# A change to a kernel

A Trainium2 kernel in Tile. Each change is traced through the code before it is run; then its result is given, and at the end why.

## The inputs

From the reference program:

~~~python
D_MODEL = 1024
BATCH = 1
SEQ = 256
DEPTH = 2
CHUNK = 64
N_MIXERS = 2
D_FF = 2816
S5_WIDTH = D_MODEL
S5_GROUP_CH = 16
S5_GROUPS = S5_WIDTH // S5_GROUP_CH
S5_STATE = 64
DT_MIN = 0.001
DT_MAX = 0.1
GMLP_BLOCK = 128
GMLP_WIDTH = D_MODEL
GMLP_HEADS = 8
GMLP_HEAD_CH = GMLP_WIDTH // GMLP_HEADS
DN_ALPHA = (2.0 * DEPTH) ** 0.25
DN_BETA = (8.0 * DEPTH) ** -0.25
LN_EPS = 1e-5
N_S5_LAYERS = (DEPTH + 1) // 2
N_GMLP_LAYERS = DEPTH // 2
kernel_name = "hybrid_s5_gmlp_macaron_deepnorm"
~~~

The reference program's inputs, by name, type and shape:

~~~text
x: float32 [1, 256, 1024]
ln_g: float32 [2, 3, 1024]
ln_b: float32 [2, 3, 1024]
ffn_w_in: float32 [2, 2, 1024, 5632]
ffn_w_out: float32 [2, 2, 2816, 1024]
s5_w_in: float32 [1, 1024, 1024]
s5_a_re: float32 [1, 64, 64]
s5_a_im: float32 [1, 64, 64]
s5_log_dt: float32 [1, 64]
s5_b_re: float32 [1, 64, 64, 16]
s5_b_im: float32 [1, 64, 64, 16]
s5_c_re: float32 [1, 64, 16, 64]
s5_c_im: float32 [1, 64, 16, 64]
s5_d: float32 [1, 1024]
s5_w_glu: float32 [1, 1024, 1024]
s5_b_glu: float32 [1, 1024]
s5_w_out: float32 [1, 1024, 1024]
g_w_in: float32 [1, 1024, 2048]
g_b_in: float32 [1, 2048]
g_ln_g: float32 [1, 1024]
g_ln_b: float32 [1, 1024]
g_w_s: float32 [1, 8, 128, 128]
g_b_s: float32 [1, 8, 128]
g_w_out: float32 [1, 1024, 1024]
~~~

## The kernel

This version passes the check below.

~~~python
import math
from contextlib import ExitStack
import concourse.bass as bass
import concourse.tile as tile
from concourse import mybir
from concourse.masks import make_identity
from concourse._compat import with_exitstack
F32 = mybir.dt.float32
F32R = mybir.dt.float32r
I32 = mybir.dt.int32
AF = mybir.ActivationFunctionType
ALU = mybir.AluOpType
PSUM = bass.MemoryType.PSUM
P = 128
D = 1024
KD = D // P
SEQ = 256
DFF = 2816
FC = 256
NCH = DFF // FC
ALPHA = math.sqrt(2.0)
EPS = 1e-5
HEADS = 8
PAIRS = 32
CT = 8
T = 4
NS = SEQ // T
TWO_PI = (6.28125, 0.0019350051879882812, 3.019916050561733e-07)
LN2 = (0.693359375, -2.12194440e-4)
ROUND = 1.5 * 2.0 ** 23
SUB = 2048
SUBS = (("ffn", 0, 0), ("s5", 0, 1), ("ffn", 0, 2), ("ffn", 1, 0), ("gmlp", 1, 1), ("ffn", 1, 2))
N_SPLIT = 5
N_RAW = 3
N_Q = 6
N_SMALL = 18
class Stream:
    def __init__(self, nc, raw_pool, split_pool):
        self.nc, self.raw_pool, self.split_pool = nc, raw_pool, split_pool
        self.specs, self.raws, self.parts = [], {}, {}
        self.n_loaded = self.n_split = self.n_done = 0
        self.background = []
        self.limit = None
    def add(self, *parts):
        self.specs.append(parts)
        return len(self.specs) - 1
    def load(self):
        i = self.n_loaded
        raw = self.raw_pool.tile([P, SUB], F32, tag="raw", name=f"raw{i}")
        for dst, src in self.specs[i]:
            self.nc.sync.dma_start(out=dst(raw), in_=src)
        self.raws[i] = raw
        self.n_loaded += 1
    def next_block(self):
        i = self.n_split
        if i == self.n_loaded:
            self.load()
        raw = self.raws.pop(i)
        hi = self.split_pool.tile([P, SUB], F32R, tag="hi", name=f"hi{i}")
        lo = self.split_pool.tile([P, SUB], F32R, tag="lo", name=f"lo{i}")
        self.parts[i] = (hi, lo)
        self.n_split += 1
        return raw, hi, lo
    def split(self, pieces=1, eng=None):
        nc = self.nc
        eng = eng or [nc.vector]
        raw, hi, lo = self.next_block()
        w = SUB // pieces
        for p in range(pieces):
            s = slice(p * w, (p + 1) * w)
            nc.scalar.copy(hi[:, s], raw[:, s])
            eng[p % len(eng)].tensor_tensor(lo[:, s], raw[:, s], hi[:, s].bitcast(F32), op=ALU.subtract)
    def split_slowly(self):
        nc = self.nc
        raw, hi, lo = self.next_block()
        nc.scalar.copy(hi, raw)
        def rest(s):
            nc.vector.tensor_tensor(lo[:, s], raw[:, s], hi[:, s].bitcast(F32), op=ALU.subtract)
        return [lambda s=slice(p, p + SUB // 2): rest(s) for p in (0, SUB // 2)]
    def fill(self):
        end = len(self.specs) if self.limit is None else self.limit
        while self.n_loaded < end and self.n_loaded - self.n_split < N_RAW:
            self.load()
    def tick(self, n=1, pieces=1, eng=None):
        while n and self.n_split < len(self.specs) and self.n_split - self.n_done < N_SPLIT:
            self.split(pieces, eng)
            self.fill()
            n -= 1
        if self.background:
            self.background.pop(0)()
    def get(self, i):
        while self.n_split <= i:
            assert self.n_split - self.n_done < N_SPLIT
            self.tick()
        return self.parts[i]
    def done(self, i):
        self.parts.pop(i)
        self.n_done += 1
@with_exitstack
def hybrid(ctx: ExitStack, tc: tile.TileContext, a: dict, out: bass.AP, subs=SUBS):
    nc = tc.nc
    pool = lambda name, bufs, **kw: ctx.enter_context(tc.tile_pool(name=name, bufs=bufs, **kw))
    const = pool("const", 1)
    raw_p = pool("raw", N_RAW)
    split_p = pool("split", N_SPLIT)
    xt_p = pool("xt", 1)
    g_p = pool("g", 2)
    gt_p = pool("gt", 7)
    ln_p = pool("ln", 1)
    st_p = pool("st", 2)
    mm_p = pool("mm", 4, space=PSUM)
    acc_p = pool("acc", 4, space=PSUM)
    ident = const.tile([P, P], F32, name="ident")
    make_identity(nc, ident)
    zero = const.tile([P, P], F32R, name="zero")
    nc.gpsimd.memset(zero.bitcast(F32), 0.0)
    mhalf = const.tile([P, 1], F32, name="mhalf")
    nc.gpsimd.memset(mhalf, -0.5)
    h = [const.tile([P, D], F32, name=f"h{t}") for t in range(2)]
    xt = xt_p.tile([P, 2, 2, KD, P], F32R, name="xt")
    xth, xtl = ([xt[:, t, j] for t in range(2)] for j in range(2))
    ws = Stream(nc, raw_p, split_p)
    def transpose_split(src, hi, lo, n, perm=False):
        ps = mm_p.tile([P, 512], F32, tag="mm", name="tps")
        for j in range(n):
            nc.tensor.transpose(ps[:, j * P:(j + 1) * P], src[:, j * P:(j + 1) * P], ident)
        v = ps[:, :n * P].rearrange("p (n t) -> p n t", n=n)
        if perm:
            v = v.rearrange("p n (k t) -> p n t k", t=T)
            hi, lo = (x.rearrange("p n (t k) -> p n t k", t=T) for x in (hi, lo))
        nc.scalar.copy(hi, v)
        nc.vector.tensor_tensor(lo, v, hi.bitcast(F32), op=ALU.subtract)
    def make_xt(t, perm=False):
        for g in range(2):
            s = slice(4 * g, 4 * g + 4)
            transpose_split(h[t][:, 512 * g:512 * g + 512], xth[t][:, s], xtl[t][:, s], 4, perm)
    def mm3(ps, xh, xl, wh, wl, start, stop):
        nc.tensor.matmul(ps, xh, wh, start=start, stop=False)
        nc.tensor.matmul(ps, xh, wl, start=False, stop=False)
        nc.tensor.matmul(ps, xl, wh, start=False, stop=stop)
    def mm3t(ps, wh, wl, k, start, stop):
        xh, xl = (xt[:, :, j, k] for j in range(2))
        nc.tensor.matmul(ps, wh, xh, start=start, stop=False)
        nc.tensor.matmul(ps, wh, xl, start=False, stop=False)
        nc.tensor.matmul(ps, wl, xh, start=False, stop=stop)
    def load_ln(li, si, eng):
        g = ln_p.tile([P, D], F32, tag="gam", name="gam")
        b = ln_p.tile([P, D], F32, tag="bet", name="bet")
        eng.dma_start(out=g, in_=a["ln_g"][li, si:si + 1, :].broadcast_to([P, D]))
        eng.dma_start(out=b, in_=a["ln_b"][li, si:si + 1, :].broadcast_to([P, D]))
        return g, b
    def rstd_of(mv, eps):
        rstd = st_p.tile([P, 2], F32, tag="rstd", name="rstd")
        nc.gpsimd.tensor_scalar(rstd[:, 0:1], mv[:, 1:2], eps, 1.0, op0=ALU.add, op1=ALU.mult)
        nc.gpsimd.tensor_tensor(rstd[:, 1:2], rstd[:, 0:1], mhalf, op=ALU.pow)
        return rstd[:, 1:2]
    def normalize(dst, src, mv, rstd, g, b):
        for n in range(2):
            s = slice(512 * n, 512 * n + 512)
            nc.vector.scalar_tensor_tensor(src[:, s], in0=src[:, s], scalar=mv[:, 0:1], in1=g[:, s], op0=ALU.subtract, op1=ALU.mult)
        for n in range(2):
            s = slice(512 * n, 512 * n + 512)
            nc.vector.scalar_tensor_tensor(dst[:, s], in0=src[:, s], scalar=rstd, in1=b[:, s], op0=ALU.mult, op1=ALU.add)
    def layernorm(t, acc, gb, hscale, eps):
        r = ln_p.tile([P, D], F32, tag="r", name="r", bufs=2)
        st = st_p.tile([P, 2, 6], F32, tag="bst", name="bst")
        for n in range(2):
            s = slice(512 * n, 512 * n + 512)
            nc.vector.scalar_tensor_tensor(r[:, s], in0=h[t][:, s], scalar=hscale, in1=acc[n], op0=ALU.mult, op1=ALU.add)
            nc.vector.bn_stats(st[:, n], r[:, s])
        mv = st_p.tile([P, 2], F32, tag="mv", name="mv")
        nc.vector.bn_aggr(mv, st)
        normalize(h[t], r, mv, rstd_of(mv, eps), *gb)
    def add_cols(w, col, width):
        ids = []
        for kh in range(2):
            src = w[512 * kh:512 * kh + 512, col:col + width].rearrange("(k p) n -> p k n", p=P)
            ids.append(ws.add((lambda raw: raw.rearrange("p (k n) -> p k n", k=4), src)))
        return ids
    def add_rows(w, row):
        src = w[row:row + 256, :].rearrange("(k p) n -> p k n", p=P)
        return ws.add((lambda raw: raw.rearrange("p (k n) -> p k n", k=2), src))
    def in_mm(ids, t, ps, ks):
        for k in ks:
            wh, wl = ws.get(ids[k // 4])
            s = slice(512 * (k % 4), 512 * (k % 4) + 512)
            mm3(ps, xth[t][:, k], xtl[t][:, k], wh[:, s], wl[:, s], k == 0, k == KD - 1)
    def done(ids):
        for i in ids:
            ws.done(i)
    def new_acc():
        return [acc_p.tile([P, 512], F32, tag="acc", name="acc") for _ in range(2)]
    def close(li, si, acc, blocks, mm, hscale, eps, first, last):
        gb = load_ln(li, si, nc.sync if first else nc.gpsimd)
        for t in range(2):
            for j, b in enumerate(blocks):
                for n, kt in [(0, 0), (0, 1), (1, 0), (1, 1)]:
                    mm(j, t, n, kt, acc[t][n])
                if t == 1:
                    ws.done(b)
                    if j == 0:
                        ws.tick(1, 2, [nc.gpsimd, nc.vector])
                elif j < len(blocks) - 1:
                    ws.tick()
            if t == 1 and not last:
                make_xt(0, next_kind[li, si] == "s5")
                ws.tick(1, 2, [nc.gpsimd, nc.vector])
            layernorm(t, acc[t], gb, hscale, eps)
            if last:
                for n in range(2):
                    s = slice(512 * n, 512 * n + 512)
                    (nc.sync, nc.scalar)[n].dma_start(out=out[0, P * t:P * t + P, s], in_=h[t][:, s])
    def plan_ffn(li, fi, fine):
        w_in, w_out = a["ffn_w_in"][li, fi], a["ffn_w_out"][li, fi]
        ids = {"in": {}, "out": {}}
        def add_in(c):
            ids["in"][c] = []
            for kh in range(2):
                parts = []
                step = 2 if fine and c == 0 else 4
                for k in range(0, 4, step):
                    for g in range(2):
                        col = g * DFF + c * FC
                        row = 512 * kh + P * k
                        src = w_in[row:row + P * step, col:col + FC].rearrange("(k p) n -> p k n", p=P)
                        dst = lambda raw, g=g, k=k, step=step: raw.rearrange("p (k g n) -> p k g n", k=4, g=2)[:, k:k + step, g, :]
                        parts.append((dst, src))
                ids["in"][c].append(ws.add(*parts))
        add_in(0)
        add_in(1)
        for c in range(2, NCH):
            add_in(c)
            ids["out"][c - 2] = add_rows(w_out, (c - 2) * FC)
        for c in (NCH - 2, NCH - 1):
            ids["out"][c] = add_rows(w_out, c * FC)
        return ids
    def ffn(ids, li, si, first, last):
        acc = [None, None]
        gts = {}
        pend = []
        def new_gt(c, m):
            if (c, m) not in gts:
                gts[c, m] = gt_p.tile([P, 2, SEQ], F32R, tag="gt", name="gt")
            return gts[c, m]
        def finish_g():
            while pend:
                c, t, g = pend.pop(0)
                ps = mm_p.tile([P, 2, P], F32, tag="mm", name="tps")
                for m in range(2):
                    nc.tensor.transpose(ps[:, m], g[:, m * P:(m + 1) * P], ident)
                for m in range(2):
                    hi, lo = (new_gt(c, m)[:, j, P * t:P * t + P] for j in range(2))
                    nc.scalar.copy(hi, ps[:, m])
                    nc.vector.tensor_tensor(lo, ps[:, m], hi.bitcast(F32), op=ALU.subtract)
        def in_act(c, t, ps):
            sgg = g_p.tile([P, 2, FC], F32, tag="sgg", name="sgg")
            sg, g = sgg[:, 0], sgg[:, 1]
            nc.scalar.activation(sg, ps[:, :FC], AF.Silu)
            nc.vector.tensor_tensor(g, ps[:, FC:], sg, op=ALU.mult)
            pend.append((c, t, g))
        def step_in(c, t):
            ps = mm_p.tile([P, 512], F32, tag="mm", name="ips")
            in_mm(ids["in"][c], t, ps, range(4))
            if t:
                finish_g()
            ws.tick()
            in_mm(ids["in"][c], t, ps, range(4, KD))
            in_act(c, t, ps)
            if t == 1:
                done(ids["in"][c])
            ws.tick()
        def chunk_in(c):
            for m in range(2):
                ps = mm_p.tile([P, 2, SEQ], F32, tag="mm", name="ips")
                for g in range(2):
                    for k in range(KD):
                        wh, wl = ws.get(ids["in"][c][k // 4])
                        s = slice(512 * (k % 4) + FC * g + P * m, 512 * (k % 4) + FC * g + P * m + P)
                        mm3t(ps[:, g], wh[:, s], wl[:, s], k, k == 0, k == KD - 1)
                    if (m, g) == (1, 1):
                        done(ids["in"][c])
                    if g:
                        act_t(c, m, ps)
                    if (m, g) == (0, 1):
                        finish_g()
                    ws.tick()
        def act_t(c, m, ps):
            sgg = g_p.tile([P, 2, SEQ], F32, tag="sgg", name="sgg")
            sg, g = sgg[:, 0], sgg[:, 1]
            x = new_gt(c, m)
            nc.scalar.activation(sg, ps[:, 0], AF.Silu)
            nc.vector.tensor_tensor(g, ps[:, 1], sg, op=ALU.mult)
            nc.scalar.copy(x[:, 0], g)
            nc.vector.tensor_tensor(x[:, 1], g, x[:, 0].bitcast(F32), op=ALU.subtract)
        def start_in():
            i = ids["in"][0]
            ps = [mm_p.tile([P, 512], F32, tag="mm", name="ips") for _ in range(2)]
            make_xt(0)
            ws.tick(1, 4)
            in_mm(i, 0, ps[0], range(4))
            make_xt(1)
            ws.tick(1, 4)
            in_mm(i, 1, ps[1], range(4))
            in_mm(i, 0, ps[0], range(4, KD))
            in_mm(i, 1, ps[1], range(4, KD))
            ws.tick(2)
            for t in range(2):
                in_act(0, t, ps[t])
            done(i)
        def mm_out(c, t, n, kt, ps):
            gh, gl = (gts[c, kt][:, j, P * t:P * t + P] for j in range(2))
            wh, wl = ws.get(ids["out"][c])
            s = slice(D * kt + 512 * n, D * kt + 512 * n + 512)
            mm3(ps, gh, gl, wh[:, s], wl[:, s], c == 0 and kt == 0, c == NCH - 1 and kt == 1)
        def step_out(c, t):
            if c == 0:
                acc[t] = new_acc()
            for kt in range(2):
                for n in range(2):
                    mm_out(c, t, n, kt, acc[t][n])
            if t == 1:
                ws.done(ids["out"][c])
            ws.tick()
        if first:
            start_in()
            chunk_in(1)
        else:
            step_in(0, 0)
            step_in(1, 0)
            make_xt(1)
            step_in(0, 1)
            step_in(1, 1)
        for c in range(2, NCH):
            chunk_in(c)
            if c < NCH - 1:
                step_out(c - 2, 0)
                step_out(c - 2, 1)
        c0 = NCH - 3
        close(li, si, acc, [ids["out"][c] for c in range(c0, NCH)], lambda j, t, n, kt, ps: mm_out(c0 + j, t, n, kt, ps),
              2 * ALPHA, 4 * EPS, first, last)
    def close_mixer(ids, li, si, operand, hscale, eps, first, last):
        def mm(j, t, n, kt, ps):
            wh, wl = ws.get(ids[j])
            k = 2 * j + kt
            s = slice(D * kt + 512 * n, D * kt + 512 * n + 512)
            mm3(ps, *operand(k, t), wh[:, s], wl[:, s], k == 0, k == KD - 1)
        acc = [new_acc(), new_acc()]
        for t in range(2):
            for n, kt in [(0, 0), (0, 1), (1, 0), (1, 1)]:
                mm(0, t, n, kt, acc[t][n])
        ws.done(ids[0])
        ws.tick()
        close(li, si, acc, ids[1:], lambda j, *args: mm(j + 1, *args), hscale, eps, first, last)
    def plan_gmlp():
        cols = [add_cols(a["g_w_in"][0], c, 512) for c in (1024, 1536, 0, 512)]
        return cols, [add_rows(a["g_w_out"][0], 256 * b) for b in range(4)]
    def load_gmlp(pool):
        row = lambda ap: ap.broadcast_to([P, ap.shape[-1]])
        b_v = pool.tile([P, D], F32, name="b_v")
        nc.gpsimd.dma_start(out=b_v, in_=row(a["g_b_in"][0:1, D:2 * D]))
        vg = pool.tile([P, D], F32, name="vg")
        nc.gpsimd.dma_start(out=vg, in_=row(a["g_ln_g"][0:1, :]))
        vb = pool.tile([P, D], F32, name="vb")
        nc.gpsimd.dma_start(out=vb, in_=row(a["g_ln_b"][0:1, :]))
        b_u = load_column(pool, a["g_b_in"][0, 0:D], "b_u")
        b_s = pool.tile([P, HEADS, P], F32, name="b_s")
        nc.gpsimd.dma_start(out=b_s.rearrange("p h i -> p (h i)"), in_=row(a["g_b_s"].rearrange("o h i -> o (h i)")))
        w_s = pool.tile([P, HEADS, P], F32, name="w_s")
        nc.gpsimd.dma_start(out=w_s, in_=a["g_w_s"][0].rearrange("h i j -> i h j"))
        w_st = pool.tile([P, HEADS, P], F32, name="w_st")
        return b_v, vg, vb, b_u, b_s, w_s, w_st
    def prepare_gmlp(par):
        w_s, w_st = par[5:]
        for q in range(2):
            ps = mm_p.tile([P, 512], F32, tag="mm", name="wps")
            for j in range(4):
                nc.tensor.transpose(ps[:, j * P:(j + 1) * P], w_s[:, 4 * q + j], ident)
            nc.scalar.copy(w_st[:, 4 * q:4 * q + 4], ps.rearrange("p (h i) -> p h i", h=4))
        nc.gpsimd.memset(w_st[64:128, :, 0:64], 0.0)
    def gmlp(plan, par, pool, li, si, first, last):
        cols, rows = plan
        b_v, vg, vb, b_u, b_s, _, w_st = par
        v = [pool.tile([P, D], F32, name=f"v{t}") for t in range(2)]
        u = [pool.tile([P, SEQ], F32, name=f"u{h}") for h in range(HEADS)]
        def step_v(c, t):
            ps = mm_p.tile([P, 512], F32, tag="mm", name="zps")
            in_mm(cols[c], t, ps, range(4))
            ws.tick()
            in_mm(cols[c], t, ps, range(4, KD))
            if t == 1:
                done(cols[c])
            ws.tick()
            return c, t, ps
        def act_v(c, t, ps):
            z = v[t][:, 512 * c:512 * c + 512]
            nc.vector.tensor_tensor(z, ps, b_v[:, 512 * c:512 * c + 512], op=ALU.add)
            nc.scalar.activation(z, z, AF.Gelu_apprx_tanh)
        def step_u(hd):
            ids = cols[2 + hd // 4]
            ps = mm_p.tile([P, SEQ], F32, tag="mm", name="zps")
            for k in range(KD):
                wh, wl = ws.get(ids[k // 4])
                s = slice(512 * (k % 4) + P * (hd % 4), 512 * (k % 4) + P * (hd % 4) + P)
                mm3t(ps, wh[:, s], wl[:, s], k, k == 0, k == KD - 1)
            nc.scalar.activation(u[hd], ps, AF.Gelu_apprx_tanh, bias=b_u[:, hd:hd + 1])
            if hd % 4 == 3:
                done(ids)
            ws.tick()
        def norm_v(t):
            st = st_p.tile([P, 2, 6], F32, tag="bst", name="bst")
            for n in range(2):
                nc.vector.bn_stats(st[:, n], v[t][:, 512 * n:512 * n + 512])
            mv = st_p.tile([P, 2], F32, tag="mv", name="mv")
            nc.vector.bn_aggr(mv, st)
            normalize(v[t], v[t], mv, rstd_of(mv, EPS), vg, vb)
        def spatial(hd):
            ps = mm_p.tile([P, 2, 2, P], F32, tag="mm", name="sps")
            for j in range(2):
                for t in range(2):
                    nc.tensor.matmul(ps[:, j, t], v[t][:, (hd + j) * P:(hd + j + 1) * P], w_st[:, hd + j], start=True, stop=True)
            for j in range(2):
                us = u[hd + j].rearrange("p (t i) -> p t i", t=2)
                x = g_p.tile([P, 2, P], F32, tag="sgg", name="x")
                nc.vector.tensor_tensor(x, ps[:, j], b_s[:, hd + j].unsqueeze(1).broadcast_to([P, 2, P]), op=ALU.add)
                nc.vector.tensor_tensor(us, us, x, op=ALU.mult)
        gated = []
        def split_g(hd):
            x = (gt_p if hd < 7 else g_p).tile([P, 2, SEQ], F32R, tag="gt" if hd < 7 else "sgg", name="gated")
            nc.scalar.copy(x[:, 0], u[hd])
            nc.vector.tensor_tensor(x[:, 1], u[hd], x[:, 0].bitcast(F32), op=ALU.subtract)
            gated.append(x)
        pend = [step_v(0, 0), step_v(1, 0)]
        make_xt(1)
        for x in pend:
            act_v(*x)
        norm_v(0)
        for c in range(2):
            act_v(*step_v(c, 1))
        norm_v(1)
        for hd in range(HEADS):
            step_u(hd)
            if hd >= 4:
                spatial(2 * hd - 8)
                for x in range(2):
                    split_g(2 * hd - 8 + x)
        close_mixer(rows, li, si, lambda k, t: [gated[k][:, j, P * t:P * t + P] for j in range(2)], ALPHA, EPS, first, last)
    def load_column(pool, src, name):
        t = pool.tile([P, CT], F32, name=name)
        with nc.allow_non_contiguous_dma(reason="1024 values, transposed"):
            nc.sync.dma_start(out=t, in_=src.rearrange("(j p) -> p j", p=P))
        return t
    def plan_s5():
        cols = [add_cols(a["s5_w_in"][0], c, 512) for c in (0, 512)]
        glu = [add_rows(a["s5_w_glu"][0], 256 * b) for b in range(4)]
        return cols, glu, [add_rows(a["s5_w_out"][0], 256 * b) for b in range(4)]
    def prepare_s5(sm, qp, dram):
        V, G = nc.vector, nc.gpsimd
        MUL, ADD, SUB = ALU.mult, ALU.add, ALU.subtract
        small = lambda name: sm.tile([P, PAIRS], F32, tag="sm", name=name, bufs=N_SMALL)
        big = lambda name, shape: qp.tile(shape, F32, tag="q", name=name)
        over = lambda x, n: x.unsqueeze(len(x.shape)).broadcast_to([*x.shape, n])
        def tt(e, o, x, y, op):
            e.tensor_tensor(o, x, y, op=op)
            return o
        def ts(e, o, x, s1, op0, s2, op1):
            e.tensor_scalar(o, x, s1, s2, op0=op0, op1=op1)
            return o
        load = nc.sync.dma_start
        m4 = sm.tile([P, PAIRS], F32, name="m4")
        val, zs = {}, []
        res = {"m4": m4, "rows": dram.tile([CT, P, 2, 4, P], F32, name="rows"), "tc": dram.tile([CT, P, D], F32, name="tc")}
        def loads():
            val["raw"] = sm.tile([PAIRS, 2, P], F32, tag="s5t", name="s5a")
            for j, nm in enumerate(("s5_a_re", "s5_a_im")):
                load(out=val["raw"][:, j], in_=a[nm][0].rearrange("(q g) p -> q (g p)", g=2))
            val["ldt"] = small("ldt")
            with nc.allow_non_contiguous_dma(reason="64 values"):
                for g in range(2):
                    src = a["s5_log_dt"].rearrange("o (q g) -> g o q", g=2)[g]
                    load(out=val["ldt"][64 * g:64 * g + 64, :], in_=src.broadcast_to([64, PAIRS]))
            res["d"] = load_column(sm, a["s5_d"][0], "s5d")
            res["bg"] = load_column(sm, a["s5_b_glu"][0], "s5bg")
        def exp(x, name):
            k, r, o = small("ek"), small("er"), small(name)
            e = [small("ee") for _ in range(2)]
            ts(G, x, x, -170.0, ALU.max, 170.0, ALU.min)
            ts(G, k, x, 1.0 / math.log(2.0), MUL, ROUND, ADD)
            ts(G, k, k, -ROUND, ADD, 1.0, MUL)
            ts(G, r, k, -LN2[0], MUL, 0.0, ADD)
            tt(G, r, x, r, ADD)
            ts(G, o, k, -LN2[1], MUL, 0.0, ADD)
            tt(G, r, r, o, ADD)
            ts(G, o, r, 1.0 / 5040.0, MUL, 1.0 / 720.0, ADD)
            for n in (120.0, 24.0, 6.0, 2.0, 1.0, 1.0):
                tt(G, o, o, r, MUL)
                ts(G, o, o, 1.0 / n, ADD, 1.0, MUL)
            ts(G, r, k, -126.0, ALU.max, 127.0, ALU.min)
            tt(G, k, k, r, SUB)
            for j, part in enumerate((r, k)):
                ts(G, e[j], part, 127.0, ADD, ROUND, ADD)
            val[name], val["e"] = o, e
        def exp_end(name):
            for e in val["e"]:
                V.tensor_scalar(e.bitcast(I32), e.bitcast(I32), 23, None, op0=ALU.logical_shift_left)
                tt(G, val[name], val[name], e, MUL)
        def turn_a():
            ps = mm_p.tile([P, 512], F32, tag="mm", name="aps")
            for j in range(2):
                nc.tensor.transpose(ps[:, PAIRS * j:PAIRS * j + PAIRS], val["raw"][:, j], ident[:PAIRS, :PAIRS])
            for j, nm in enumerate(("ar", "ai")):
                val[nm] = small(nm)
                nc.scalar.copy(val[nm], ps[:, PAIRS * j:PAIRS * j + PAIRS])
            exp(val["ldt"], "dt")
        def angle():
            exp_end("dt")
            th, n, x = tt(G, small("th"), val["ai"], val["dt"], MUL), small("n"), small("x")
            ts(G, n, th, 1.0 / (2.0 * math.pi), MUL, ROUND, ADD)
            ts(G, n, n, -ROUND, ADD, 1.0, MUL)
            for part in TWO_PI:
                ts(G, x, n, -part, MUL, 0.0, ADD)
                tt(G, th, th, x, ADD)
            ts(G, th, th, 3.1415925, ALU.min, -3.1415925, ALU.max)
            val["th"] = th
        def magnitude():
            exp(tt(G, small("adr"), val["ar"], val["dt"], MUL), "mag")
        def sines():
            cs, sn = small("cs"), small("sn")
            nc.scalar.activation(cs, val["th"], AF.Sin, scale=0.5)
            nc.scalar.activation(sn, val["th"], AF.Sin)
            val["cs"], val["sn"] = cs, sn
            exp_end("mag")
        def lambdas():
            cs, sn, mag, ar, ai = (val[x] for x in ("cs", "sn", "mag", "ar", "ai"))
            tt(G, cs, cs, cs, MUL)
            ts(G, cs, cs, -2.0, MUL, 1.0, ADD)
            lr, li, den, t1 = small("lr"), small("li"), small("den"), small("t1")
            tt(G, m4, mag, mag, MUL)
            tt(G, m4, m4, m4, MUL)
            tt(G, lr, mag, cs, MUL)
            tt(G, li, mag, sn, MUL)
            tt(G, den, ar, ar, MUL)
            tt(G, t1, ai, ai, MUL)
            tt(G, den, den, t1, ADD)
            val.update(lr=lr, li=li, den=den)
        def coefs():
            lr, li, den, ar, ai = (val[x] for x in ("lr", "li", "den", "ar", "ai"))
            V.reciprocal(den, den)
            lm, t1, t2 = small("lm"), small("t1"), small("t2")
            val["fac"] = big("fac", [P, 2 * T, 2, PAIRS])
            cf = [val["fac"][:, t] for t in range(T)]
            cr, ci = (cf[T - 1][:, j] for j in range(2))
            ts(G, lm, lr, -1.0, ADD, 1.0, MUL)
            tt(G, t1, lm, ar, MUL)
            tt(G, t2, li, ai, MUL)
            tt(G, cr, t1, t2, ADD)
            tt(G, t1, li, ar, MUL)
            tt(G, t2, lm, ai, MUL)
            tt(G, ci, t1, t2, SUB)
            tt(G, cr, cr, den, MUL)
            tt(G, ci, ci, den, MUL)
            for t in reversed(range(T - 1)):
                (cr, ci), (lcr, lci) = ((cf[x][:, 0], cf[x][:, 1]) for x in (t + 1, t))
                tt(G, t1, lr, cr, MUL)
                tt(G, t2, li, ci, MUL)
                tt(G, lcr, t1, t2, SUB)
                tt(G, t1, lr, ci, MUL)
                tt(G, t2, li, cr, MUL)
                tt(G, lci, t1, t2, ADD)
            G.tensor_scalar(res["bg"], res["bg"], 0.5, 0.0, op0=MUL, op1=ADD)
            val["cf"] = cf
        def spread():
            cq = val["fac"][:, T:].rearrange("p a b c -> p (a b c)").rearrange("p (r j s) -> p r j s", r=2, s=4)
            for t in range(T):
                for sq in range(4):
                    G.tensor_copy(cq[32 * t:32 * t + 32, :, :, sq], val["cf"][t][32 * sq:32 * sq + 32])
            val["cq"] = cq
        def seed():
            zc, zn = zs[-1] if zs else (val["cs"], val["sn"])
            oc, os, t1, t2 = small("zc"), small("zs"), small("zt"), small("zu")
            tt(G, t1, zn, zn, MUL)
            tt(G, t2, zc, zc, MUL)
            tt(G, oc, t2, t1, SUB)
            tt(G, os, zc, zn, MUL)
            ts(G, os, os, 2.0, MUL, 0.0, ADD)
            tt(G, t1, oc, oc, MUL)
            tt(G, t2, os, os, MUL)
            tt(G, t1, t1, t2, ADD)
            ts(G, t1, t1, -0.5, MUL, 1.5, ADD)
            tt(G, oc, oc, t1, MUL)
            tt(G, os, os, t1, MUL)
            zs.append((oc, os))
        def grow(x, level, z):
            L = 1 << level
            zc, zn = (over(v, L) for v in z)
            c, s = (x[:, j, :, 0:L] for j in range(2))
            oc, os = (x[:, j, :, L:2 * L] for j in range(2))
            if "tmp" not in val:
                val["tmp"] = sm.tile([P, 256], F32, tag="s5t", name="s5t")
            t = val["tmp"][:, 0:z[0].shape[1] * L].rearrange("p (q k) -> p q k", k=L)
            tt(G, oc, c, zc, MUL)
            tt(G, t, s, zn, MUL)
            tt(G, oc, oc, t, SUB)
            tt(G, os, c, zn, MUL)
            tt(G, t, s, zc, MUL)
            tt(G, os, os, t, ADD)
        def base_table(level):
            if level == 0:
                val["base"] = ln_p.tile([P, 2, PAIRS, 16], F32, tag="gam", name="base")
                G.memset(val["base"][:, 0, :, 0:1], 1.0)
                G.memset(val["base"][:, 1, :, 0:1], 0.0)
            grow(val["base"], level, zs[level + 1])
        def table(ct, level):
            q = slice(4 * ct, 4 * ct + 4)
            if level == 4:
                val["tb"] = gt_p.tile([P, 2, 4, NS], F32, tag="gt", name="tb")
                for j in range(2):
                    G.tensor_copy(val["tb"][:, j, :, 0:16], val["base"][:, j, q])
            grow(val["tb"], level, [z[:, q] for z in zs[level + 1]])
            if level == 5:
                G.dma_start(out=res["tc"][ct, :, 0:512], in_=val["tb"].rearrange("p j q k -> p (j q k)"))
        def load_b(j):
            nm = ("s5_b_re", "s5_b_im")[j]
            bq = val["bq", j] = qp.tile([P, PAIRS, 4, 16], F32, tag="c", name=f"bq{j}", bufs=2)
            src = a[nm][0].rearrange("(q g) (b p) c -> g b p q c", g=2, b=2)
            for sq in range(4):
                load(out=bq[0:32, :, sq], in_=src[sq // 2, sq % 2])
        def copy_b(j, n):
            nc.scalar.copy(val["bq", j][n:2 * n], val["bq", j][0:n])
        def b_rows(j, part):
            if "s" not in val:
                val["s"] = ln_p.tile([P, 8, 4, 2, 16], F32, tag="bet", name="s")
                V.memset(val["s"], 0.0)
            h = slice(8 * part, 8 * part + 8)
            prod = big("prod", [P, 2, 8, 4, 16])
            for i in range(2):
                tt(V, prod[:, i], val["bq", i][:, h], over(val["cq"][:, i ^ j, h], 16), MUL)
            for g in range(2):
                x = slice(2 * g, 2 * g + 2)
                tt(V, val["s"][:, :, x, g], prod[:, 0, :, x], prod[:, 1, :, x], (SUB, ADD)[j])
        def b_turn(j, part):
            w = big("w", [P, 8, P])
            V.transpose(w.rearrange("p j s -> p (j s)"), val["s"].rearrange("p j s g c -> p (j s g c)"))
            load(out=res["rows"][2 * part:2 * part + 2, :, j].rearrange("t p q s -> p t q s"),
                 in_=w.rearrange("p (t q) s -> p t q s", t=2))
        def b_load():
            b = val["b"] = big("b", [P, 2, PAIRS, 16])
            for j, nm in enumerate(("s5_b_re", "s5_b_im")):
                load(out=b[:, j], in_=a[nm][0].rearrange("(q g) p c -> (g p) q c", g=2))
            val["bar"] = [ln_p.tile([P, PAIRS, 2, 16], F32, tag="r", name=f"bar{j}", bufs=2) for j in range(2)]
            for x in val["bar"]:
                G.memset(x, 0.0)
        def b_bar(j):
            prod = big("prod", [P, 2, PAIRS, 16])
            for i in range(2):
                tt(V, prod[:, i], val["b"][:, i], over(val["cf"][T - 1][:, i ^ j], 16), MUL)
            for g in range(2):
                s = slice(64 * g, 64 * g + 64)
                tt(V, val["bar"][j][s, :, g], prod[s, 0], prod[s, 1], (SUB, ADD)[j])
        def c_load(j):
            cz = val["cz", j] = big(f"cz{j}", [P, PAIRS, 32])
            V.memset(cz, 0.0)
            src = a[("s5_c_re", "s5_c_im")[j]][0].rearrange("(q g) c (b p) -> g b c q p", g=2, b=2)
            for sq in range(4):
                r = 32 * sq + 16 * (sq // 2)
                load(out=cz[r:r + 16], in_=src[sq // 2, sq % 2])
        def c_turn(j):
            x = qp.tile([P, 2, PAIRS, 32], F32, tag="c", name=f"cm{j}", bufs=2)
            val["c", 0, j], val["c", 1, j] = x[:, 0], x[:, 1]
            res["c", j] = x
            V.transpose(x[:, 0].rearrange("p q c -> p (q c)"), val["cz", j].rearrange("p q c -> p (q c)"))
            if j:
                V.tensor_scalar(x[:, 0], x[:, 0], -1.0, None, op0=MUL)
        def c_lam(d, j, part, e):
            if part == 0:
                if d > 1:
                    val["c", d, j] = big("cl", [P, PAIRS, 32])
                tt(e, val["c", d, j], val["c", d - 1, j], over(val["lr"], 32), MUL)
            elif part == 1:
                val["t4"] = big("t4", [P, PAIRS, 32])
                tt(e, val["t4"], val["c", d - 1, 1 - j], over(val["li"], 32), MUL)
            else:
                tt(e, val["c", d, j], val["c", d, j], val["t4"], (ADD, SUB)[j])
                if d > 1:
                    s = 512 + 256 * (d - 2) + 128 * j
                    nc.gpsimd.dma_start(out=res["tc"][:, :, s:s + 128].rearrange("t p x -> p t x"),
                                        in_=val["c", d, j].rearrange("p (t q) c -> p t (q c)", t=CT))
        def k_products(d):
            if d == 0:
                val["k"] = big("k", [P, CT, 3, 32])
                res["k"] = dram.tile([P, CT * 3 * 32], F32, name="kd")
            n = 2 if d == 0 else 1
            ps = mm_p.tile([P, CT, n, 32], F32, tag="mm", name="kps")
            for ct in range(CT):
                for j in range(2):
                    for q in range(4):
                        rhs = res["c", j][:, :, 4 * ct + q] if d == 0 else val["c", d, j][:, 4 * ct + q].unsqueeze(1)
                        nc.tensor.matmul(ps[32 * q:32 * q + 32, ct], val["bar"][j][:, 4 * ct + q].rearrange("p g c -> p (g c)"),
                                         rhs, start=j == 0, stop=j == 1, tile_position=(0, 32 * q))
            nc.scalar.copy(val["k"][:, :, d:d + n], ps)
            if d:
                nc.gpsimd.dma_start(out=res["k"], in_=val["k"].rearrange("p t d c -> p (t d c)"))
        def call(f, *args):
            return lambda: f(*args)
        none = lambda: None
        work_p = [loads] + [none] * 4 + [turn_a] + [none] * 3 + [angle, magnitude] + [none] * 3 + [sines, lambdas, none, coefs, spread]
        work_p += [seed] * 7 + [call(base_table, l) for l in range(4)]
        work_p += [call(table, ct, l) for ct in range(CT) for l in range(4, 6)]
        work_v = [none] * 2 + [call(load_b, j) for j in range(2)] + [b_load] + [none] * 5 + [call(copy_b, j, n) for j in range(2) for n in (32, 64)]
        work_v += [none] * 6 + [call(b_bar, j) for j in range(2)] + [call(c_load, j) for j in range(2)]
        for part in range(4):
            for j in range(2):
                work_v += [call(b_rows, j, part), call(b_turn, j, part)]
        work_v += [call(c_turn, j) for j in range(2)]
        work_v += [call(c_lam, 1, j, part, V) for j in range(2) for part in range(3)]
        work_p += [none] * (len(work_v) - len(work_p))
        work_p += [call(c_lam, d, j, part, G) for d in (2, 3) for j in range(2) for part in range(3)]
        work_v += [none] * 5 + [call(k_products, 0)] + [none] * 5 + [call(k_products, 2)]
        n = max(len(work_p), len(work_v))
        work_p += [none] * (n - len(work_p))
        work_v += [none] * (n - len(work_v))
        ws.background += [call(lambda x, y: (x(), y()), x, y) for x, y in zip(work_p, work_v)]
        return res
    def s5(plan, res, qp, li, si, first, last):
        cols, glu, rows = plan
        V, G = nc.vector, nc.gpsimd
        MUL, ADD, SUB = ALU.mult, ALU.add, ALU.subtract
        y = [ln_p.tile([P, 4, SEQ], F32, tag="r", name="y", bufs=2) for _ in range(2)]
        uu = [qp.tile([P, 16, 2, NS // 2], F32, tag="q", name="uu") for _ in range(2)]
        w = [qp.tile([P, 2, 4, P], F32, tag="q", name="w") for _ in range(2)]
        tcs = [qp.tile([P, D], F32, tag="q", name="tc") for _ in range(2)] + [ln_p.tile([P, D], F32, tag="gam", name="tc")]
        buf, pend = {}, []
        def buffers():
            buf["yps"] = [mm_p.tile([P, 512], F32, tag="mm", name="yps")[:, 0:SEQ] for _ in range(2)]
        def early_buffers():
            t = [gt_p.tile([P, 2, 4, NS], F32, tag="gt", name="rot") for _ in range(7)]
            buf.update(p=t[0:2], v=t[2], s=t[3], o=t[4:6], h=t[6],
                       pps=[mm_p.tile([P, 2, 4, NS], F32, tag="mm", name="pps") for _ in range(2)])
        def step(c, t, mid=lambda: None):
            ps = acc_p.tile([P, 512], F32, tag="acc", name="ups")
            in_mm(cols[c], t, ps, range(4))
            mid()
            in_mm(cols[c], t, ps, range(4, KD))
            ut = g_p.tile([P, 512], F32, tag="sgg", name="ut")
            nc.scalar.copy(ut, ps)
            V.transpose(uu[c][:, :, t], ps.rearrange("p (q c) -> p q c", c=32))
            pend.append((c, t, ut))
            if t == 1:
                done(cols[c])
        def turn_u():
            c, t, ut = pend.pop(0)
            ps = acc_p.tile([P, 4, P], F32, tag="acc", name="tu")
            for j in range(4):
                nc.tensor.transpose(ps[:, j], ut[:, P * j:P * j + P], ident)
            dst = y[c].rearrange("p j (t h k) -> p j t h k", t=T, h=2)[:, :, :, t]
            nc.scalar.copy(dst, ps.rearrange("p j (t k) -> p j t k", t=T))
        def load_w(ct):
            nc.sync.dma_start(out=w[ct % 2], in_=res["rows"][ct])
        def load_tc(ct):
            nc.sync.dma_start(out=tcs[ct % 3], in_=res["tc"][ct])
        def inject(ct):
            ps = buf["pps"][ct % 2]
            for j in range(2):
                for q in range(4):
                    rhs = uu[ct // 4][:, 4 * (ct % 4) + q].rearrange("p h k -> p (h k)")
                    nc.tensor.matmul(ps[:, j, q], w[ct % 2][:, j, q], rhs, start=True, stop=True)
        def turned(dst, src, ct):
            tab = tcs[ct % 3][:, 0:512].rearrange("p (j q k) -> p j q k", j=2, q=4)
            for j in range(2):
                V.tensor_tensor(dst[j], src, tab[:, j].unsqueeze(1).broadcast_to([P, 2, 4, NS]), op=MUL)
        def sums(dst, src, ops):
            c, s = src
            for j in range(2):
                x, z = (c[:, 0], s[:, 1]) if j == 0 else (c[:, 1], s[:, 0])
                G.tensor_tensor(dst[:, j], x, z, op=ops[j])
        def scan(ct):
            for j in range(2):
                for q in range(4):
                    f = res["m4"][:, 4 * ct + q:4 * ct + q + 1].broadcast_to([P, NS])
                    V.tensor_tensor_scan(buf["s"][:, j, q], f, buf["v"][:, j, q], 0.0, op0=MUL, op1=ADD)
        def read_out(ct):
            x = buf["h"]
            ps = buf["yps"][ct % 2].rearrange("p (t k) -> p t k", t=T)
            u = y[ct // 4][:, ct % 4].rearrange("p (t k) -> p t k", t=T)
            c2 = tcs[ct % 3][:, 512:D].rearrange("p (d j q c) -> p d j q c", d=2, j=2, q=4)
            qs = [slice(32 * q, 32 * q + 32) for q in range(4)]
            for j in range(2):
                for q in range(4):
                    nc.tensor.matmul(ps[qs[q], T - 1], res["c", j][:, 0, 4 * ct + q], x[:, j, q], start=j == 0, stop=j == 1,
                                     tile_position=(0, 32 * q))
            for d in range(T - 1):
                for q in range(4):
                    nc.tensor.matmul(ps[qs[q], d:T - 1], kd[qs[q], ct, d], u[qs[q], 0:T - 1 - d], start=d == 0, stop=False,
                                     tile_position=(32 * q, 32 * q))
            for t in range(T - 1):
                for j in range(2):
                    for q in range(4):
                        c = res["c", j][:, 1, 4 * ct + q] if t == 0 else c2[:, t - 1, j, q]
                        nc.tensor.matmul(ps[qs[q], t, 1:NS], c, x[:, j, q, 0:NS - 1], start=False, stop=t == T - 2 and j == 1,
                                         tile_position=(0, 32 * q))
        def activate(ct):
            yc = y[ct // 4][:, ct % 4]
            V.scalar_tensor_tensor(yc, in0=yc, scalar=res["d"][:, ct:ct + 1], in1=buf["yps"][ct % 2], op0=MUL, op1=ADD)
            nc.scalar.activation(yc, yc, AF.Gelu_apprx_tanh)
            nc.scalar.copy(yx(ct, 0), yc.rearrange("p (t k) -> p t k", t=2))
        def yx(ct, j):
            return xt[:, :, j, ct]
        def split_y(ct):
            yc = y[ct // 4][:, ct % 4]
            G.tensor_tensor(yx(ct, 1), yc.rearrange("p (t k) -> p t k", t=2), yx(ct, 0).bitcast(F32), op=SUB)
        acc = []
        def open_gate():
            for _ in range(4):
                x = acc_p.tile([P, 2, 256], F32, tag="acc", name="gacc")
                nc.tensor.matmul(x.rearrange("p n t -> p (n t)"), zero, zero.unsqueeze(1).broadcast_to([P, 4, P]), start=True, stop=False)
                acc.append(x)
        def gate(ct):
            wh, wl = ws.get(glu[ct // 2])
            yh, yl = (yx(ct, j) for j in range(2))
            for n in range(CT):
                s = slice(D * (ct % 2) + P * n, D * (ct % 2) + P * n + P)
                o = acc[n // 2][:, n % 2]
                nc.tensor.matmul(o, wh[:, s], yh, start=False, stop=False)
                nc.tensor.matmul(o, wh[:, s], yl, start=False, stop=False)
                nc.tensor.matmul(o, wl[:, s], yh, start=False, stop=ct == CT - 1 and n % 2 == 1)
            if ct % 2:
                ws.done(glu[ct // 2])
        def half(n):
            return (buf["p"][0], buf["p"][1], buf["v"], buf["s"])[n // 2][:, n % 2].rearrange("p q k -> p (q k)")
        def tanh(n):
            nc.scalar.activation(half(n), acc[n // 2][:, n % 2], AF.Tanh, bias=res["bg"][:, n:n + 1], scale=0.5)
        def finish(n):
            x = half(n)
            z = buf["o"][n % 2][:, 0].rearrange("p q k -> p (q k)")
            V.scalar_tensor_tensor(z.rearrange("p (k t) -> p t k", t=T), in0=x.rearrange("p (t k) -> p t k", t=T), scalar=1.0,
                                   in1=y[n // 4][:, n % 4].rearrange("p (t k) -> p t k", t=T), op0=ADD, op1=MUL)
            z = z.rearrange("p (t k) -> p t k", t=2)
            nc.scalar.copy(yx(n, 0), z)
            V.tensor_tensor(yx(n, 1), z, yx(n, 0).bitcast(F32), op=SUB)
        ws.limit = glu[-1] + 1
        for ct in range(2):
            load_w(ct)
        for ct in range(2):
            load_tc(ct)
        step(0, 0)
        step(1, 0)
        turn_u()
        make_xt(1, True)
        turn_u()
        step(0, 1)
        def start():
            early_buffers()
            inject(0)
            load_w(2)
            turned(buf["p"], buf["pps"][0], 0)
            sums(buf["v"], buf["p"], (ADD, SUB))
            turn_u()
            scan(0)
            turned(buf["o"], buf["s"], 0)
            sums(buf["h"], buf["o"], (SUB, ADD))
        step(1, 1, start)
        kd = ln_p.tile([P, CT, 3, 32], F32, tag="bet", name="kd")
        nc.sync.dma_start(out=kd.rearrange("p t d c -> p (t d c)"), in_=res["k"])
        load_tc(2)
        later = []
        slow = lambda: later.extend(ws.split_slowly())
        rest = lambda: later.pop(0)() if later else None
        slow()
        buffers()
        for i in range(CT + 2):
            if i + 1 < CT:
                inject(i + 1)
            if i + 3 < CT:
                load_w(i + 3)
            if i == 1:
                turn_u()
                open_gate()
            if 0 < i < CT:
                turned(buf["p"], buf["pps"][i % 2], i)
            rest()
            if 0 <= i - 1 < CT:
                read_out(i - 1)
                if i + 2 < CT:
                    load_tc(i + 2)
            if 0 <= i - 2 < CT:
                gate(i - 2)
            if 0 < i < CT:
                sums(buf["v"], buf["p"], (ADD, SUB))
            if 0 < i < CT:
                scan(i)
                turned(buf["o"], buf["s"], i)
                sums(buf["h"], buf["o"], (SUB, ADD))
            if 0 <= i - 1 < CT:
                activate(i - 1)
                split_y(i - 1)
            rest()
            if i == 1:
                ws.limit = None
            ws.fill()
            if i in (0, 1, 2, 3, 4, 5, 7):
                slow()
        while later:
            rest()
        tanh(0)
        for n in range(CT):
            if n + 1 < CT:
                tanh(n + 1)
            finish(n)
        close_mixer(rows, li, si, lambda k, t: (xth[t][:, k], xtl[t][:, k]), 2 * ALPHA, 4 * EPS, first, last)
    next_kind = {x[1:]: y[0] for x, y in zip(subs, subs[1:])}
    with tc.manual_schedule():
        plans = []
        for n, (kind, li, si) in enumerate(subs):
            if kind == "ffn":
                plans.append(plan_ffn(li, si // 2, n == 0))
            elif kind == "gmlp":
                plans.append(plan_gmlp())
            else:
                plans.append(plan_s5())
        nc.sync.dma_start(out=h[0], in_=a["x"][0, 0:P, :])
        ws.load()
        nc.sync.dma_start(out=h[1], in_=a["x"][0, P:2 * P, :])
        ws.fill()
        kinds = [k for k, _, _ in subs]
        if kinds[0] != "ffn":
            make_xt(0, kinds[0] == "s5")
        stack = None
        for n, (kind, li, si) in enumerate(subs):
            first, last = n == 0, n == len(subs) - 1
            nxt = kinds[n + 1] if kind == "ffn" and not last else kind
            if nxt != "ffn":
                if stack is None:
                    stack = ExitStack()
                    if nxt == "gmlp":
                        gm = stack.enter_context(tc.tile_pool(name="gm", bufs=1))
                        par = load_gmlp(gm)
                        ws.background += [lambda: None] * 12 + [lambda: prepare_gmlp(par)]
                    else:
                        sm = stack.enter_context(tc.tile_pool(name="sm", bufs=1))
                        qp = stack.enter_context(tc.tile_pool(name="qp", bufs=N_Q))
                        dr = stack.enter_context(tc.tile_pool(name="dr", bufs=1, space=bass.MemoryType.DRAM))
                        res = prepare_s5(sm, qp, dr)
            if kind == "s5" or kind == "gmlp":
                print("left", len(ws.background))
                while ws.background:
                    ws.background.pop(0)()
            if kind == "ffn":
                ffn(plans[n], li, si, first, last)
            elif kind == "gmlp":
                gmlp(plans[n], par, gm, li, si, first, last)
            else:
                s5(plans[n], res, qp, li, si, first, last)
            if kind != "ffn":
                stack.close()
                stack = None
_INS = ["x", "ln_g", "ln_b", "ffn_w_in", "ffn_w_out", "s5_w_in", "s5_a_re", "s5_a_im", "s5_log_dt", "s5_b_re", "s5_b_im",
        "s5_c_re", "s5_c_im", "s5_d", "s5_w_glu", "s5_b_glu", "s5_w_out", "g_w_in", "g_b_in", "g_ln_g", "g_ln_b",
        "g_w_s", "g_b_s", "g_w_out"]
def kernel(**inputs):
    import numpy as _np
    import concourse.bacc as _bacc
    from concourse.bass_utils import run_bass_kernel_spmd as _run
    nc = _bacc.Bacc("TRN2", target_bir_lowering=False, num_devices=1)
    arrays, aps = {}, {}
    for name in _INS:
        v = _np.ascontiguousarray(inputs[name])
        arrays[f"in_{name}"] = v
        aps[name] = nc.dram_tensor(f"in_{name}", v.shape, mybir.dt.from_np(v.dtype), kind="ExternalInput").ap()
    out = nc.dram_tensor("out_0", (1, SEQ, D), F32, kind="ExternalOutput").ap()
    with tile.TileContext(nc) as tc:
        hybrid(tc, aps, out)
    r = _run(nc, [arrays], core_ids=[0])
    return r.results[0]["out_0"]
~~~

## The check

Each version is built for the chip and then run in the instruction-level simulator with its race detector on. The run must end, and the outputs must be finite and agree with the reference within bounds. A version can fail by a data race, a semaphore race, a deadlock, NaN or inf, wrong values, a read of memory that it has not written, or a refusal by the build. The simulator fills memory that was never written with NaN and refuses most reads of bytes that still belong to an earlier tile. Tile gives a tile its slot at its first write; tiles of one tag take their slots in the order in which the code first writes them, while other ready work may be reordered; a deadlock over slots is found when the kernel is built.

## Change 1, to the kernel above

~~~diff
--- before.py
+++ after.py
@@ -618,14 +618,15 @@
             grow(val["tb"], level, [z[:, q] for z in zs[level + 1]])
             if level == 5:
                 G.dma_start(out=res["tc"][ct, :, 0:512], in_=val["tb"].rearrange("p j q k -> p (j q k)"))
-        def load_b(j):
+        def load_b(j, half):
             nm = ("s5_b_re", "s5_b_im")[j]
-            bq = val["bq", j] = qp.tile([P, PAIRS, 4, 16], F32, tag="c", name=f"bq{j}", bufs=2)
+            bq = val["bq", j, half] = big(f"bq{j}", [P, 16, 4, 16])
             src = a[nm][0].rearrange("(q g) (b p) c -> g b p q c", g=2, b=2)
             for sq in range(4):
-                load(out=bq[0:32, :, sq], in_=src[sq // 2, sq % 2])
-        def copy_b(j, n):
-            nc.scalar.copy(val["bq", j][n:2 * n], val["bq", j][0:n])
+                load(out=bq[0:32, :, sq], in_=src[sq // 2, sq % 2][:, 16 * half:16 * half + 16])
+        def copy_b(j, half, n):
+            bq = val["bq", j, half]
+            nc.scalar.copy(bq[n:2 * n], bq[0:n])
         def b_rows(j, part):
             if "s" not in val:
                 val["s"] = ln_p.tile([P, 8, 4, 2, 16], F32, tag="bet", name="s")
@@ -633,7 +634,8 @@
             h = slice(8 * part, 8 * part + 8)
             prod = big("prod", [P, 2, 8, 4, 16])
             for i in range(2):
-                tt(V, prod[:, i], val["bq", i][:, h], over(val["cq"][:, i ^ j, h], 16), MUL)
+                bq = val["bq", i, part // 2][:, 8 * (part % 2):8 * (part % 2) + 8]
+                tt(V, prod[:, i], bq, over(val["cq"][:, i ^ j, h], 16), MUL)
             for g in range(2):
                 x = slice(2 * g, 2 * g + 2)
                 tt(V, val["s"][:, :, x, g], prod[:, 0, :, x], prod[:, 1, :, x], (SUB, ADD)[j])
@@ -705,16 +707,27 @@
         work_p = [loads] + [none] * 4 + [turn_a] + [none] * 3 + [angle, magnitude] + [none] * 3 + [sines, lambdas, none, coefs, spread]
         work_p += [seed] * 7 + [call(base_table, l) for l in range(4)]
         work_p += [call(table, ct, l) for ct in range(CT) for l in range(4, 6)]
-        work_v = [none] * 2 + [call(load_b, j) for j in range(2)] + [b_load] + [none] * 5 + [call(copy_b, j, n) for j in range(2) for n in (32, 64)]
-        work_v += [none] * 6 + [call(b_bar, j) for j in range(2)] + [call(c_load, j) for j in range(2)]
-        for part in range(4):
-            for j in range(2):
-                work_v += [call(b_rows, j, part), call(b_turn, j, part)]
-        work_v += [call(c_turn, j) for j in range(2)]
-        work_v += [call(c_lam, 1, j, part, V) for j in range(2) for part in range(3)]
-        work_p += [none] * (len(work_v) - len(work_p))
-        work_p += [call(c_lam, d, j, part, G) for d in (2, 3) for j in range(2) for part in range(3)]
-        work_v += [none] * 5 + [call(k_products, 0)] + [none] * 5 + [call(k_products, 2)]
+        work_p += [none] * 3 + [call(c_lam, d, j, part, G) for d in (2, 3) for j in range(2) for part in range(3)]
+        work_v = {}
+        def place(at, step, *items):
+            for i, x in enumerate(items):
+                work_v.setdefault(at + i * step, []).append(x)
+        copies = lambda half: [call(copy_b, j, half, n) for j in range(2) for n in (32, 64)]
+        rows = lambda part: [call(f, j, part) for j in range(2) for f in (b_rows, b_turn)]
+        place(2, 1, *[call(c_load, j) for j in range(2)])
+        place(4, 1, b_load, *[call(load_b, j, 0) for j in range(2)])
+        place(9, 1, *[call(c_turn, j) for j in range(2)])
+        place(11, 1, *copies(0))
+        place(18, 1, *[call(c_lam, 1, j, part, V) for j in range(2) for part in range(3)])
+        place(24, 1, call(b_bar, 0), call(b_bar, 1))
+        place(27, 2, *rows(0), *rows(1))
+        place(31, 1, call(k_products, 0))
+        place(30, 1, call(load_b, 0, 1))
+        place(42, 1, call(load_b, 1, 1))
+        place(43, 1, *copies(1))
+        place(46, 1, *rows(2), *rows(3))
+        place(61, 1, call(k_products, 2))
+        work_v = [(lambda fs: lambda: [f() for f in fs])(work_v.get(i, [])) for i in range(max(work_v) + 1)]
         n = max(len(work_p), len(work_v))
         work_p += [none] * (n - len(work_p))
         work_v += [none] * (n - len(work_v))
~~~

### Trace

1. The diff, hunk by hunk.
 - `load_b(j, half)`: the tile was `[P, PAIRS, 4, 16]` in tag "c". It is now `big(...)` `[P, 16, 4, 16]` in tag "q", and each DMA takes 16 of the 32 pairs.
 - `copy_b(j, half, n)`: the same doubling copies on ScalarE, per half.
 - `b_rows`: reads `val["bq", i, part // 2]`, rows `8 * (part % 2)` onward.
 - The schedule: `c_lam` for d=2,3 follows 3 `none`s in `work_p`. `work_v` becomes a table of indexed items. `c_load` and `c_turn` come early, and `k_products(0)` moves to 31.

2. Shapes. A half is 16·4·16 = 1024 floats = 4096 bytes. The other "q" tiles of `prepare_s5` are `prod` 2·8·4·16 = 1024, `w` 8·128 = 1024, `b` 1024, `cz`, `cl` and `t4` 1024, `fac` 8·2·32 = 512 and `k` 8·3·32 = 768 floats. The slot stays 4 KiB. Tag "c" keeps only `cm`, 2·32·32 floats = 8 KiB, so its slots do not grow. Space closes.

3. Index range in `b_rows`. Part 0 gives half 0, rows 0..7; part 1 half 0, 8..15; part 3 half 1, 8..15. `cq[:, i ^ j, h]` keeps the global 8·part. The source slice `[:, 16 * half:16 * half + 16]` cuts the q axis of p q c. The values match.

4. Item indices, from the lists.
 - `work_p`: loads 0, turn_a 5, angle 9, magnitude 10, sines 14, lambdas 15, coefs 17, spread 18, seeds 19-25, base_table 26-29, table 30-45, none 46-48. `c_lam(2,0,·)` is 49-51, `c_lam(2,1,·)` 52-54, and d=3 55-60.
 - `work_v`: c_load 2,3; b_load 4; load_b(·,0) 5,6; c_turn 9,10; copies 11-14; c_lam d=1 18-23; b_bar 24,25; rows(0) and rows(1) at 27,29,...,41; load_b(0,1) 30; k_products(0) 31; load_b(1,1) 42; copies(1) 43-46; rows(2) 46-49; rows(3) 50-53; k_products(2) 61.
 - Each item runs `(x(), y())`, so `work_p` comes first.

5. Who writes before the first read? `lr` and `li` are written at 15 and read at 18. `cf` is written at 17 and read at 24; `cq` at 18 and read at 27. `bar` is set at 4 and filled at 24-25, then read at 31. `val["c",1,j]` is done by 23, before k_products(0). At 46 the last copy is placed before `b_rows(0,2)`, so half 1 is full. Names and data order hold.

6. Operands. The ScalarE copies go 0:32 to 32:64 and 0:64 to 64:128 inside SBUF, as before, on smaller free sizes. No new kind of instruction or operand appears.

7. Tag "r": are `bar0` and `bar1`, which fill both slots, released late? Ticks before `close`: 3 in `start_in`, 4 in `chunk_in(1)`, 9·4 = 36 and 8·2 = 16, so 59, items 0..58. `close` at t=0 runs items 59 and 60, then `layernorm(0)` first writes `r`; item 61 (the last reader of `bar`) follows at t=1, j=0. So VectorE waits for TensorE work that the code places later. That work needs `cl` tiles of d=2, which GpSimd writes ahead of the layernorm's `rstd`, and PSUM evacuations issued earlier. TensorE waits on nothing behind `r`, so by itself this is a stall rather than a cycle.

8. Tag "q", `bufs=N_Q` = 6, first trips. Items 2-6 hold cz0, cz1, b, bq0a, bq1a: 5. c_turn frees both cz: 3. `fac` at 17: 4. The `t4` at 19 and 22 and the `prod` at 24 and 25 each make 5 for a moment; after 25 `b` is freed: bq0a, bq1a, fac.

9. Middle trip. Item 30 adds bq0b and item 31 adds `prod`, then `k`. `k` is first written by `nc.scalar.copy(val["k"][:, :, d:d + n], ps)` and last read by the DMA in k_products(2), item 61. From 31 to 39 the lasting set is bq0a, bq1a, fac, bq0b, k: 5, plus one passing `prod` or `w`: 6. This just fits, since each `w` frees after its DMA. After 39 both "a" halves go; 42 adds bq1b, giving fac, bq0b, bq1b, k.

10. Last trips.
 - 49: `cl` for (2,0) on GpSimd: 5 lasting. Then `w`: 6.
 - 50: `t4` takes the slot of that `w` once it is stored. Then `prod` of `b_rows(0,3)` is a seventh tile and must wait for `t4`. Item 51 reads `t4` on GpSimd with no need of VectorE, so the slot returns and `prod` proceeds.
 - 51: `w` of `b_turn(0,3)`: 6 with the five lasting.
 - 52: x is `c_lam(2,1,0)`, which first writes `val["c", 2, 1] = big("cl", ...)`. It takes the sixth slot when that `w` has been stored. y is `b_rows(1,3)`, whose first instruction writes `prod`.

11. Can any of the six be released for this `prod`? The holders are fac, bq0b, bq1b, k, cl(2,0), cl(2,1).
 - `fac` (through `cq`), bq0b and bq1b are last read by `tt(V, prod[:, i], bq, over(val["cq"]...), MUL)` in this very `b_rows(1,3)`, which cannot start without the slot.
 - `k` waits for k_products(2).
 - cl(2,0) and cl(2,1) are read by d=3 and by `rhs` of k_products(2).
 - d=3 (55 onward) writes more `cl`, and item 53 writes another `t4`; all are "q" tiles behind this `prod`.
 - k_products(2) needs c(2,0) and c(2,1) complete. c(2,1) needs part 2 at 54, hence the `t4` of 53, hence a slot after `prod`.
 None can be freed: a closed cycle.

12. Could the order of first writes save it? If `prod` went ahead of cl(2,1) there would be room. But tiles of one tag are first written in code order, and `(x(), y())` puts the `cl` before the `prod`. The earlier kernel kept both bq tiles in tag "c" and wrote `k` only after the last `b_rows`, so the same place held fewer "q" tiles. The count of 7 against 6 belongs to this change.

13. Weighing. Index arithmetic, data order, shapes and space hold, and tag "r" only stalls. The "q" slots run out at item 52, on every schedule that keeps the tag's first-write order, and the build should find this cycle before any value is computed. The forecast is a deadlock over slots.

Verdict before the run: it deadlocks (chance of passing: 4 in 100).

### Result

The version deadlocked.

~~~text
DeadlockException: Deadlock detected!
Tile prod_2233 (needed by I-2234, InstTensorTensor from kernel.py::463) is waiting for a slot of tag 'q' of pool 'qp' (bufs=6); all of that tag's slots are held by bq0_1400, bq1_1901, cl_2123, cl_2231, fac_858, k_1442.
Tile raw34_2254 (needed by I-2255, InstDMACopy from kernel.py::51) is waiting for a slot of tag 'raw' of pool 'raw' (bufs=3); all of that tag's slots are held by raw31_2070, raw32_2091, raw33_2229.
If the tiles on a line above must be live at the same time, raise bufs= for their tag or give some of them another tag.
  line 982, in kernel: with tile.TileContext(nc) as tc:
~~~

## Trying a fix

Steps 10 and 11 found it: prod_2233 is the `prod` of item 52, and fac_858, bq0_1400, bq1_1901, k_1442, cl_2123 and cl_2231 are its six holders. The raw34_2254 line follows from the stopped VectorE. The second `cl` has to come after the last `b_rows`.

~~~diff
--- before.py
+++ after.py
@@ -708,5 +708,5 @@
         work_p += [seed] * 7 + [call(base_table, l) for l in range(4)]
         work_p += [call(table, ct, l) for ct in range(CT) for l in range(4, 6)]
-        work_p += [none] * 3 + [call(c_lam, d, j, part, G) for d in (2, 3) for j in range(2) for part in range(3)]
+        work_p += [none] * 4 + [call(c_lam, d, j, part, G) for d in (2, 3) for j in range(2) for part in range(3)]
         work_v = {}
         def place(at, step, *items):
@@ -727,5 +727,5 @@
         place(43, 1, *copies(1))
         place(46, 1, *rows(2), *rows(3))
-        place(61, 1, call(k_products, 2))
+        place(59, 1, call(k_products, 2))
         work_v = [(lambda fs: lambda: [f() for f in fs])(work_v.get(i, [])) for i in range(max(work_v) + 1)]
         n = max(len(work_p), len(work_v))
~~~

The second `cl` now comes at item 53. At 52 the holders are `fac`, both `bq`, `k` and one `cl`, so `prod` is the sixth. At 51 `w` waits for `t4`, which GpSimd frees alone at 52. `k_products(2)` at 59 follows its last input at 55 and releases `bar` before `layernorm(0)` writes `r`. No space is added. The remaining risk is a later fault that the deadlock hid. Chance of passing: 88 in 100.

The patched version passed the check.

The run confirms that the slots of tag "q" now suffice and that no second fault was hidden; the patched version was not run on a chip. The patch cures the fault. It gives up one item of earliness in `c_lam` and the placing of `k_products(2)` at 61; that second hunk was not tested alone. "The second `cl` has to come after the last `b_rows`" is too strong: writing item 52's `prod` before its `cl` also leaves `prod` a slot.

## Why change 1 failed

First writes of one tag keep code order, by the check's description, and a full tag needs a holder whose last use does not depend on the waiting tile. At item 52 no holder had one. In the original kernel `bq` sat in tag "c", and the last `b_rows` (item 38) came before the first d=2 `c_lam` (item 48), so no `cl` was live beside `prod`.

On a chip. The build stops while the instructions are being ordered, so no program exists and nothing reaches a chip.

The trace in hindsight. Steps 10 to 12 decided it, and they hold. Step 12 left out that in the original every `cl` also came after the last `b_rows`. Step 5 asks for the first reads but names later ones: `coefs` at item 17 already reads `lr` and `li`, and `spread` at 18 already reads `cf`. Each of these reads still follows its writer, so the step's conclusion stands.

Step 7's "so 59" counts only explicit ticks; `get` may call `self.tick()` too, so it is a floor. As for its reading of tag "r" as a stall, the failing version stopped at item 52, and the patched version has `k_products(2)` at 59, as the original did.

The second message line, on tag `raw`, was not foreseen. Whether the first hunk of the patch alone would do was not run.

To carry over. When a change moves tiles into a shared tag, or reorders the work that writes and reads a tag's tiles, list the live tiles of that tag item by item, in first-write order. At each full count, check that some holder's last use, read or write, does not depend on the tile that waits.
